# A change to a kernel

A Trainium2 kernel in raw Bass. Each change is traced through the code before it is run; then its result is given, and at the end why.

## The inputs

From the reference program:

~~~python
D_MODEL = 1024
BATCH = 1
SEQ = 2048
DEPTH = 1
CHUNK = 64
MIX_WIDTH = D_MODEL
ATTN_WIDTH = MIX_WIDTH // 2
SGU_WIDTH = MIX_WIDTH - ATTN_WIDTH
HEAD_DIM = 64
N_HEADS = ATTN_WIDTH // HEAD_DIM
KV_HEADS = 2
GQA_GROUP = N_HEADS // KV_HEADS
WINDOW = 128
WINDOW_CHUNKS = WINDOW // CHUNK
ROPE_THETA = 10000.0
SGU_BLOCK = 128
SGU_GROUPS = 4
SGU_GROUP_DIM = SGU_WIDTH // SGU_GROUPS
Q_DIM = N_HEADS * HEAD_DIM
KV_DIM = KV_HEADS * HEAD_DIM
IN_DIM = Q_DIM + 2 * KV_DIM + 2 * SGU_WIDTH
D_FF = int(math.ceil((8 * D_MODEL / 3) / 256) * 256)
NORM_EPS = 1e-6
NEG_INF = -1e30
kernel_name = "hymba_swa_sink_gmlp_sandwich_block"
_drawn_inputs = setup_inputs
def setup_inputs(seed: int = 0) -> dict:
    key = jax.random.key(seed)
    ks = jax.random.split(key, 18)
    f32 = jnp.float32
    def gain(k, n):
        return 1.0 + 0.05 * jax.random.normal(k, (DEPTH, n), f32)
    return {
        "x": jax.random.normal(ks[0], (BATCH, SEQ, D_MODEL), f32),
        "norm_mix_pre": gain(ks[1], D_MODEL),
        "norm_mix_post": gain(ks[2], D_MODEL),
        "w_in": jax.random.normal(ks[3], (DEPTH, D_MODEL, IN_DIM), f32) * D_MODEL ** -0.5,
        "attn_sinks": 0.5 * jax.random.normal(ks[4], (DEPTH, N_HEADS), f32),
        "sgu_ln_g": gain(ks[5], SGU_WIDTH),
        "sgu_ln_b": 0.02 * jax.random.normal(ks[6], (DEPTH, SGU_WIDTH), f32),
        "sgu_w": jax.random.normal(ks[7], (DEPTH, SGU_GROUPS, SGU_BLOCK, SGU_BLOCK), f32) * SGU_BLOCK ** -0.5,
        "sgu_b": 1.0 + 0.1 * jax.random.normal(ks[8], (DEPTH, SGU_GROUPS, SGU_BLOCK), f32),
        "norm_out_attn": gain(ks[9], ATTN_WIDTH),
        "norm_out_sgu": gain(ks[10], SGU_WIDTH),
        "w_out": jax.random.normal(ks[11], (DEPTH, MIX_WIDTH, D_MODEL), f32) * MIX_WIDTH ** -0.5,
        "norm_ffn_pre": gain(ks[12], D_MODEL),
        "norm_ffn_post": gain(ks[13], D_MODEL),
        "w_gate": jax.random.normal(ks[14], (DEPTH, D_MODEL, D_FF), f32) * D_MODEL ** -0.5,
        "w_up": jax.random.normal(ks[15], (DEPTH, D_MODEL, D_FF), f32) * D_MODEL ** -0.5,
        "w_down": jax.random.normal(ks[16], (DEPTH, D_FF, D_MODEL), f32) * D_FF ** -0.5,
    }
def setup_inputs(seed=0):
    import zlib
    import numpy as np
    out = dict(_drawn_inputs(seed))
    spreads = {}
    factors = {'attn_sinks': 8.0, 'sgu_ln_g': 3.015, 'sgu_ln_b': 7.019}
    for name, (base, spread) in spreads.items():
        noise = np.random.default_rng([zlib.crc32(name.encode()), seed]).standard_normal(out[name].shape)
        drawn = base * np.exp(spread * noise) if base else spread * noise
        out[name] = __import__('jax').numpy.asarray(drawn.astype(out[name].dtype))
    for name, factor in factors.items():
        out[name] = (out[name] * factor).astype(out[name].dtype)
    return out
~~~

## The kernel

This version passes the check below. Parts that the changes do not touch are left out, as marked.

~~~python
import numpy as np
import concourse.bass as bass
from concourse import mybir
F32 = mybir.dt.float32
F32R = mybir.dt.float32r
BF16 = mybir.dt.bfloat16
ALU = mybir.AluOpType
ACT = mybir.ActivationFunctionType
AX_X = mybir.AxisListType.X
P = 128
SEQ, D = 2048, 1024
KD = D // P
TILES = SEQ // P
# ... lines 14 to 21 left out
DFF = 2816
BLK = 1024
NB = SEQ // BLK
BT = BLK // P
BP = BT // 2
GW = 256
NG = DFF // GW
GROUPS = NB * NG
HK = KD // 2
Q = HK * P
ZQ = QKV // 2
NP = TILES // 2
# ... lines 34 to 40 left out
def build_kernel(nc, x, x_q, w_uv, w_qkv, w_out, w_gu, w_dn, gain_in, gain_out, post_mix, pre_ffn,
                 post_ffn, sinks, ln_g, ln_b, sgu_wt, sgu_bt, rope, out):
    mix_d = nc.dram_tensor("mix_d", (SEQ, D), F32).ap()
    hl_d = nc.dram_tensor("hl_d", (NP, P, 2, 7, Q), F32).ap()
    x1_d = nc.dram_tensor("x1_d", (SEQ, D), F32).ap()
    h2_d = nc.dram_tensor("h2_d", (NB, P, BP, 7, Q), F32).ap()
    act_d = nc.dram_tensor("act_d", (NB, P, 7, BP, NG, P), F32).ap()
    KB = 1024
    START = 1152
    def at(name, kb, shape, dt=F32):
        return nc.alloc_sbuf_tensor_at(name, [P] + list(shape), dt, offset=START + int(kb * KB))
    w_at = [168 - 16 * i for i in range(7)]
    wu_raw = [at(f"wu_raw{i}", kb + 8, [HK, SW]) for i, kb in enumerate(w_at)]
    wu_lo = [at(f"wu_lo{i}", kb + 8, [HK, SW], F32R) for i, kb in enumerate(w_at)]
    wu_hi = [at(f"wu_hi{i}", kb, [HK, SW], F32R) for i, kb in enumerate(w_at)]
    lb_raw = [at(f"lb_raw{i}", 30 * i, [8, Q]) for i in range(2)]
    lb_lo = [at(f"lb_lo{i}", 30 * i, [8, Q], F32R) for i in range(2)]
    lb_hi = [at(f"lb_hi{i}", 30 * i + 16, [7, Q], F32R) for i in range(2)]
    xs = [at(f"xs{i}", 60 + 4 * i, [D]) for i in range(2)]
    lng, lnb = at("lng", 68, [SW]), at("lnb", 70, [SW])
    bp1, bp5, bu2, bu3 = (at(n, 184 + 2 * i, [SW]) for i, n in enumerate(("bp1", "bp5", "bu2", "bu3")))
    bv12, bv21, bv22 = (at(n, 192 + 2 * i, [SW]) for i, n in enumerate(("bv12", "bv21", "bv22")))
# ... lines 63 to 66 left out
    squares1 = [at(f"squares1_{i}", 214 + 2 * i, [D], BF16) for i in range(2)]
    wu_b11, wu_b12, wu_b22 = (at(n, kb, [HK, SW]) for n, kb in (("wu_b11", 192), ("wu_b12", 206), ("wu_b22", 184)))
    wq_raw = [at(f"wq_raw{i}", kb + 6, [HK, ZQ]) for i, kb in enumerate(w_at)]
    wq_lo = [at(f"wq_lo{i}", kb + 6, [HK, ZQ], F32R) for i, kb in enumerate(w_at)]
    wq_hi = [at(f"wq_hi{i}", kb, [HK, ZQ], F32R) for i, kb in enumerate(w_at)]
    wq_in = {q: at(f"wq_in{q}", kb, [HK, ZQ]) for q, kb in ((B22, 8), (B21, 0), (B12, 60), (B11, 22))}
# ... lines 73 to 78 left out
    ap1, ap5, au2, au3 = (at(n, 184 + 1.5 * i, [ZQ]) for i, n in enumerate(("ap1", "ap5", "au2", "au3")))
# ... lines 80 to 92 left out
    wout_raw = [at(f"wout_raw{c}", kb, [D]) for c, kb in enumerate(raw_at)]
    wout_hi = [at(f"wout_hi{c}", kb, [D], F32R) for c, kb in enumerate(wo_hi_at)]
    wout_lo = [at(f"wout_lo{c}", kb, [D], F32R) for c, kb in enumerate(wo_lo_at)]
    mixT_hi = [at(f"mixT_hi{i}", 32 + 4 * i, [D], F32R) for i in range(2)]
    mixT_lo = [at(f"mixT_lo{i}", 40 + 4 * i, [D], F32R) for i in range(2)]
    mixin = [at(f"mixin{i}", 48 + 4 * i, [D]) for i in range(2)]
    xres = [at(f"xres{i}", 56 + 4 * i, [D]) for i in range(2)]
    ytmp = at("ytmp", 112, [D])
    quarters = at("quarters", 202, [8, Q])
    postm = at("postm", 188, [D])
# ... lines 103 to 109 stand in the diff
    t_at = [80, 32]
    t_raw = [at(f"t_raw{u}", kb, [8, Q]) for u, kb in enumerate(t_at)]
    t_lo = [at(f"t_lo{u}", kb, [8, Q], F32R) for u, kb in enumerate(t_at)]
    t_hi = [at(f"t_hi{u}", kb + 16, [7, Q], F32R) for u, kb in enumerate(t_at)]
    th = [at(f"th{i}", 184 + 2 * i, [512]) for i in range(2)]
    v12, v21, u2, u3, p1, p5, v22 = (at(n, 188 + 2 * i, [512]) for i, n in enumerate(("v12", "v21", "u2", "u3", "p1", "p5", "v22")))
    ac = at("ac", 202, [8, 512])
    sil = at("sil", 110, [4, 512])
    tb_hi_at, tb_lo_at = [0, 22], [80, 44]
    tb_raw = [at(f"tb_raw{i}", kb, [NG, 512]) for i, kb in enumerate(tb_lo_at)]
# ... lines 120 to 132 stand in the diff
        place[0] += (4 * int(np.prod(shape)) + 31) // 32 * 32 / KB
        return t
    ident = small("ident", P)
    gq, gcol_out = small("gq", 2 * KD), small("gcol_out", KD)
# ... lines 137 to 153 left out
    S = nc.alloc_psum_tensor("S", [P, 2, 512], F32)
# ... lines 155 to 158 left out
    GU = [[T0[:, :], T1[:, :], ZA[:, 0, :], ZA[:, 1, :]], [ZB[:, 0, :], ZB[:, 1, :], S[:, 0, :], S[:, 1, :]]]
    DN = [T0[:, :], T1[:, :]]
    BANK = (0, 1, 2, 3, 0, 1, 3)
    QB = [ZA[:, 0, 0:ZQ], ZA[:, 1, 0:ZQ], ZB[:, 0, 0:ZQ], ZB[:, 1, 0:ZQ]]
    sem = nc.alloc_semaphore
    def pair(name):
        return [sem(f"{name}{i}") for i in range(2)]
# ... lines 166 to 171 stand in the diff
    w_sum, w_hi_done, w_split = sem("w_sum"), sem("w_hi_done"), sem("w_split")
    hl_out, norm_step = sem("hl_out"), sem("norm_step")
    ssx_done, msx_ready, rstdx_ready = sem("ssx_done"), sem("msx_ready"), sem("rstdx_ready")
    in_done, in_copied, u2_first, u3_first = sem("in_done"), sem("in_copied"), sem("u2_first"), sem("u3_first")
# ... lines 176 to 190 left out
    wout_in = [sem(f"wout_in{c}") for c in range(KD)]
# ... lines 192 to 196 left out
    rstdy_ready, h2n_done, h2T_full = sem("rstdy_ready"), sem("h2n_done"), sem("h2T_full")
    quarter_done, sums_done = sem("quarter_done"), sem("sums_done")
# ... lines 199 to 202 left out
    prod_done, pcopy_done = sem("prod_done"), sem("pcopy_done")
# ... lines 204 to 218 left out
    def chunk(c):
        return slice(c * P, (c + 1) * P)
    def final_tile(f):
        return 2 * f + 1 if f < TILES // 2 else 2 * f - TILES
    def add_x1(e, f):
# ... lines 224 to 226 left out
        e.tensor_tensor(y[:, t, :], y[:, t, :], x1r[f % 2][:, :], ALU.add).then_inc(out_done, 1)
    def over_groups(e, body):
        for b in range(NB):
            body(b * NG, b, True, False)
            with e.Fori(1, NG - 1) as g:
                body(b * NG + g, b, False, False)
            body(b * NG + NG - 1, b, False, True)
    block = nc.Block()
    with block:
        @block.sync
        def _(e):
            e.dma_start(gq[:, :], gain_in).then_inc(gains_in, 16)
            def load_xq(j):
                if j >= 2:
                    e.wait_ge(in_done, 7 * (j - 1))
                if j >= 3:
                    e.wait_ge(hl_out, 64 * (j - 2))
                e.dma_start(lb_raw[j % 2][:, 0:4, :], x_q[NP - 1 - j, :, :, :]).then_inc(xq_in[j % 2], 16)
# ... lines 245 to 249 left out
            def store_hl(j, c):
                first, end = ((1, 4), (4, 8))[c]
                e.wait_ge(lsplit, 3 * j + (1, 3)[c])
                e.dma_start(hl_d[NP - 1 - j, :, 0, first - 1:end - 1, :],
                            lb_hi[j % 2][:, first - 1:end - 1, :].bitcast(F32)).then_inc(hl_out, 16)
                e.dma_start(hl_d[NP - 1 - j, :, 1, first - 1:end - 1, :],
                            lb_lo[j % 2][:, first:end, :].bitcast(F32)).then_inc(hl_out, 16)
            def store_mixB(j):
# ... lines 258 to 265 stand in the diff
            load_xq(1)
            load_xs(0)
            e.dma_start(sgu_w[:, :, :], sgu_wt).then_inc(consts, 16)
            for dst, src in ((sgub, sgu_bt), (sinkb, sinks), (lng, ln_g), (lnb, ln_b), (gcol_out, gain_out)):
                e.dma_start(dst[:, :], src).then_inc(consts, 16)
            load_xs(1)
            load_xq(2)
            load_xs(2)
            store_hl(1, 0)
            store_hl(1, 1)
# ... lines 276 to 286 stand in the diff
            load_wq(B12)
            e.wait_ge(in_done, 7 * (NP - 2) + 4)
            e.wait_ge(hl_out, 64 * (NP - 2))
            load_wq(B11)
# ... lines 291 to 313 left out
            def load_wout(c):
# ... lines 315 to 318 left out
                e.dma_start(wout_raw[c][:, :], w_out[chunk(c), :]).then_inc(wout_in[c], 16)
# ... lines 320 to 329 left out
            for j in range(NP - 1):
# ... lines 331 to 338 left out
                if j == 0:
                    e.dma_start(xa_raw[0][:, :, :], x_q[NP - 1, :, 0:2, :]).then_inc(xq_in[0], 16)
                    e.dma_start(xa_raw[1][:, :, :], x_q[NP - 1, :, 2:4, :]).then_inc(xq_in[1], 16)
# ... lines 342 to 368 left out
            def h2_store(j):
                e.wait_ge(sums_done, 4 * j + 4)
                e.dma_start(h2_d[j // BP, :, j % BP, :, :], quarters[:, 1:8, :]).then_inc(h2_out, 16)
            def load_s(b, i):
                e.dma_start(s_raw[i][:, :, :], h2_d[b, :, :, UP_PRODUCTS[i][0], :]).then_inc(s_in[i], 16)
            def load_t(n):
                if n >= 2:
                    e.wait_ge(prod_done, 7 * n - 8)
                e.dma_start(t_raw[n % 2][:, 0:4, :], w_gu[n // 2 % NG, n % 2, :, :, :]).then_inc(t_in[n % 2], 16)
            def act_store(g):
                e.wait_ge(act_sums, 4 * g + 4)
                e.dma_start(act_d[g // NG, :, :, :, g % NG, :].rearrange("p s t n -> p (s t) n"),
                            ac[:, 1:8, :].rearrange("p s (t n) -> p (s t) n", n=P)).then_inc(act_out, 16)
            def tile2(k):
                j, par = k // 2, k % 2
                if k == 1:
                    store_mixA(TILES - 1)
                if k + 3 < TILES:
# ... lines 387 to 406 stand in the diff
                    load_t(0)
                    e.wait_ge(h2_out, 16 * BP)
                    for i in range(3):
                        load_s(0, i)
            load_t(2)
            h2_store(TILES // 2 - 1)
            for g in range(GROUPS):
                if g:
                    load_t(2 * g + 1)
                    if g == NG:
                        e.wait_ge(prod_done, 14 * g)
                        load_s(1, 6)
                        load_t(2 * g + 2)
                    act_store(g - 1)
                if g and g != NG and g + 1 < GROUPS:
                    load_t(2 * g + 2)
                if g == NG - 1:
                    e.wait_ge(h2_out, 8 * TILES)
                    for i in range(6):
                        e.wait_ge(prod_done, 7 * (2 * g + 1) + i + 1)
                        load_s(1, i)
            half = [slice(0, 6), slice(6, NG)]
# ... lines 429 to 432 left out
            def load_sb(it):
# ... lines 434 to 436 left out
                e.dma_start(sb_raw[it % 2][:, :, :], act_d[m // BP, :, DOWN_PRODUCTS[i], m % BP, :, :])\
                    .then_inc(sb_in[it % 2], 16)
            def load_x1(f):
                if f >= 2:
                    e.wait_ge(out_done, f - 1)
                e.dma_start(x1r[f % 2][:, :], x1_d[rows(final_tile(f)), :]).then_inc(x1r_in[f % 2], 16)
            def store_out(f):
                t = final_tile(f)
                e.wait_ge(out_done, f + 1)
                e.dma_start(out[rows(t), :], y[:, t, :]).then_inc(out_stored, 16)
            e.wait_ge(prod_done, 7 * (2 * GROUPS - 1))
# ... lines 448 to 454 stand in the diff
                i, m = it // (TILES // 2), it % (TILES // 2)
                if it + 2 == BP:
                    e.wait_ge(act_out, 16 * GROUPS)
                if it + 2 < 7 * TILES // 2:
# ... lines 459 to 461 left out
                if it == 0:
                    act_store(GROUPS - 1)
# ... lines 464 to 495 left out
            for c, half in enumerate((slice(512, D), slice(0, 512))):
# ... lines 497 to 597 left out
                if f < TILES - 1:
                    add_x1(e, f)
        @block.scalar
        def _(e):
# ... lines 602 to 608 stand in the diff
                e.wait_ge(xq_in[j % 2], 16 * (j // 2) + 16)
                for kh in range(2):
                    for k in range(HK):
                        quads = q[:, 2 * kh:2 * kh + 2, k * P:(k + 1) * P]
                        ins = e.activation(quads, quads, ACT.Copy, scale=gq[:, 8 * kh + k:8 * kh + k + 1])
                ins.then_inc(xq_scaled, 1)
            def left_hi(j, c):
# ... lines 616 to 619 left out
                else:
                    e.wait_ge(xq_scaled, j + 1)
# ... lines 622 to 625 left out
                e.activation(lb_hi[b][:, first - 1:end - 1, :], lb_raw[b][:, first:end, :], ACT.Copy).then_inc(lhi_done, 1)
            def wu_hi_part(slot, src, ks=slice(0, HK)):
                e.activation(wu_hi[slot][:, ks, :], src[:, ks, :], ACT.Copy).then_inc(w_hi_done, 1)
            def stats_x(j):
# ... lines 630 to 636 left out
                e.activation(msx[:, :], ssx[:, :], ACT.Copy, scale=1.0 / D, bias=EPS).then_inc(msx_ready, 1)
# ... lines 638 to 804 left out
            def exps(k):
# ... lines 806 to 812 left out
                for h in range(NH):
                    e.activation(probs[:, chunk(h)], S[:, h // PAIRS, chunk(h % PAIRS)],
                                 ACT.Exp, bias=mneg[:, h:h + 1], scale=HD ** -0.5,
                                 accum_out=den[:, h:h + 1]).then_inc(exp_done, 1)
            def probs_half(k):
# ... lines 818 to 820 left out
                e.activation(probsT[:, 0:512], S[:, 0, :], ACT.Copy).then_inc(pTa_done, 1)
# ... lines 822 to 834 left out
            def again_hi(c):
                if c == 0:
                    e.wait_ge(xq_scaled, NP + 1)
# ... lines 838 to 848 left out
            def mix_squares(k):
# ... lines 850 to 856 left out
                e.activation(msm[:, par:par + 1], ssm[:, par:par + 1], ACT.Copy, scale=1.0 / D,
                             bias=EPS).then_inc(msm_ready, 1)
            def x1_squares(k):
                par = k % 2
                e.wait_ge(x1_done, k + 1)
                e.activation(squares2[:, :], xres[par][:, :], ACT.Square,
                             accum_out=ssy[:, par:par + 1]).then_inc(ssy_done, 1)
                e.wait_ge(ssy_done, k + 1)
                e.activation(msy[:, par:par + 1], ssy[:, par:par + 1], ACT.Copy, scale=1.0 / D,
                             bias=EPS).then_inc(msy_ready, 1)
# ... lines 867 to 920 left out
            x1_squares(0)
            squares_A(TILES - 1)
            def quarter_copies(k, j, odd, first=False):
                if not (odd or first):
                    e.wait_ge(h2_out, 16 * j)
                for i in range(2):
                    e.wait_ge(h2T_full, 2 * k + i + 1)
                    e.activation(quarters[:, (0, 3)[i] if odd else 1 + i, :], S[:, i, :], ACT.Copy)\
                        .then_inc(quarter_done, 1)
            def tile2(k, split):
                if k + 1 < TILES:
                    mix_hi(k + 1)
                if split == 1:
                    s_hi_part(0, 0)
                if split == 2:
                    s_hi_part(0, 1)
                    s_hi_part(0, 2)
# ... lines 938 to 945 stand in the diff
            def t_hi_parts(n, u):
                e.wait_ge(t_in[u], 8 * (n - u) + 16)
                if not isinstance(n, int) or n >= 2:
                    e.wait_ge(prod_done, 7 * n - 8)
                e.activation(t_hi[u][:, 0:3, :], t_raw[u][:, 1:4, :], ACT.Copy).then_inc(t_hi_done, 1)
                e.wait_ge(tsum_done, 4 * n + 2)
                e.activation(t_hi[u][:, 3:5, :], t_raw[u][:, 4:6, :], ACT.Copy).then_inc(t_hi_done, 1)
                e.wait_ge(tsum_done, 4 * n + 4)
# ... lines 954 to 989 stand in the diff
                if not (first and b == 0):
                    e.wait_ge(sil_done, 4 * g)
                tanh(1, GU[0][0])
                e.wait_ge(v12_done, n + 1)
# ... lines 994 to 998 left out
                copies(n + 1, 1)
                if not (last and b + 1 == NB):
                    t_hi_parts(n + 2, 0)
                if last and b + 1 < NB:
                    for i in range(4):
                        s_hi_part(b + 1, i)
            over_groups(e, group)
            half = [slice(0, 6), slice(6, NG)]
            def tb_hi_part(i, c):
                e.activation(tb_hi[i % 2][:, half[c], :], tb_raw[i % 2][:, half[c], :], ACT.Copy).then_inc(tb_hi_done, 1)
            def sb_hi_part(it):
# ... lines 1010 to 1012 left out
                e.activation(sb_hi[it % 2][:, :, :], sb_raw[it % 2][:, :, :], ACT.Copy).then_inc(sb_hi_done, 1)
            def squares(f):
# ... lines 1015 to 1020 left out
                e.activation(msf[:, c], ssf[:, c], ACT.Copy, scale=1.0 / D, bias=EPS).then_inc(msf_ready, 1)
# ... lines 1022 to 1025 left out
            for c in range(2):
                e.wait_ge(tb_in[c], 16)
                if c == 0:
                    e.wait_ge(prod_done, 7 * (2 * GROUPS - 1) + 2)
                tb_hi_part(0, c)
            e.wait_ge(prod_done, 7 * (2 * GROUPS - 1) + 3)
            sb_hi_part(0)
            for it in range(7 * TILES // 2):
                i, m = it // (TILES // 2), it % (TILES // 2)
                if it == 0:
                    e.wait_ge(prod_done, 7 * (2 * GROUPS - 1) + 4)
# ... lines 1037 to 1055 left out
            e.activation(msl[:, :], ssl[:, 1:2], ACT.Copy, scale=1.0 / D, bias=EPS).then_inc(ssl_done, 1)
            squares_half(0)
        @block.vector
        def _(e):
            def scale_xq(j):
                q = lb_raw[j % 2]
                e.wait_ge(xq_in[j % 2], 16 * (j // 2) + 16)
                if j == 0:
                    e.wait_ge(gains_in, 16)
                e.tensor_tensor(q[:, 0:4, :].rearrange("p q (k n) -> p (q k) n", n=P),
                                q[:, 0:4, :].rearrange("p q (k n) -> p (q k) n", n=P),
                                gq[:, :].unsqueeze(2).to_broadcast([P, 2 * KD, P]), ALU.mult).then_inc(xq_scaled, 1)
            def first_lo(c):
# ... lines 1069 to 1071 left out
                e.tensor_tensor(lb_lo[0][:, dst, :], lb_raw[0][:, src, :], lb_hi[0][:, hi, :].bitcast(F32),
                                ALU.subtract).then_inc(lsplit, 1)
            def left_sums(j):
                q = lb_raw[j % 2]
                e.wait_ge(xq_scaled, j + 1)
# ... lines 1077 to 1082 left out
            def left_lo(j, c):
# ... lines 1084 to 1087 left out
                e.tensor_tensor(lb_lo[b][:, first:end, :], lb_raw[b][:, first:end, :],
# ... lines 1089 to 1111 left out
            def gate(j, par):
# ... lines 1113 to 1118 left out
                for g in range(SG):
                    ins = e.scalar_tensor_tensor(out=sB[par][:, chunk(g)], in0=bank[:, chunk(g)], scalar=sgub[:, g:g + 1],
                                                 in1=gu[par][:, chunk(g)], op0=ALU.add, op1=ALU.mult)
                ins.then_inc(sB_done, 1)
            def norm_stats(j, par):
# ... lines 1124 to 1133 left out
                e.scalar_tensor_tensor(out=tn[par][:, :], in0=src[:, :], scalar=mv[:, par, 0:1], in1=lng[:, :],
                                       op0=ALU.subtract, op1=ALU.mult).then_inc(norm_step, 1)
            def normed(j, par):
# ... lines 1137 to 1143 left out
                e.scalar_tensor_tensor(out=vn[par][:, :], in0=tn[par][:, :], scalar=rstdv[:, par:par + 1], in1=lnb[:, :],
                                       op0=ALU.mult, op1=ALU.add).then_inc(vn_ready, 1)
# ... lines 1146 to 1191 left out
                    e.tensor_tensor(wq_raw[6][:, :, :], wq_in[B21][:, :, :], wq_r2[:, :, :],
                                    ALU.subtract).then_inc(w_sum, 1)
            def wq_lo_part(i):
                t = UP_PRODUCTS[i][1]
# ... lines 1196 to 1207 stand in the diff
            first_lo(2)
            wu_lo_part(5, wu_b22, 4)
            wu_sum(1)
            wu_sum(2)
# ... lines 1212 to 1300 left out
            def rope_products(k):
# ... lines 1302 to 1313 left out
                e.scalar_tensor_tensor(out=ropeA[:, :].rearrange("p (h d) -> p h d", d=32),
                                       in0=zr.rearrange("p (h d) -> p h d", d=32), scalar=r,
                                       in1=c[:, :, 0:32].to_broadcast([P, 20, 32]), op0=ALU.mult,
                                       op1=ALU.mult).then_inc(rope_mul, 1)
                zz = zr.rearrange("p (h t d) -> p h t d", t=2, d=32)
                rb = ropeB[:, :].rearrange("p (h t d) -> p h t d", t=2, d=32)
                for a in range(2):
                    e.scalar_tensor_tensor(out=rb[:, :, a, :], in0=zz[:, :, 1 - a, :], scalar=r,
                                           in1=c[:, :, 32 + 32 * a:64 + 32 * a].to_broadcast([P, 10, 32]),
                                           op0=ALU.mult, op1=ALU.mult).then_inc(rope_mul, 1)
# ... lines 1324 to 1331 left out
            def maxima(k):
                e.wait_ge(s_full, k + 1)
                first_q = S[0:CH, :, :].rearrange("p a (h n) -> p (a h) n", n=P)[:, :, CH:P]
# ... lines 1335 to 1337 left out
                e.tensor_reduce(mraw[:, :], S[:, :, :].rearrange("p a (h n) -> p (a h) n", n=P), AX_X,
                                ALU.max).then_inc(soft_step, 1)
                e.wait_ge(soft_step, 4 * k + 2)
                e.scalar_tensor_tensor(out=mtop[:, :], in0=mraw[:, :], scalar=HD ** -0.5, in1=sinkb[:, :],
                                       op0=ALU.mult, op1=ALU.max).then_inc(soft_step, 1)
                e.wait_ge(soft_step, 4 * k + 3)
                e.tensor_scalar(mneg[:, :], mtop[:, :], -1.0, None, ALU.mult).then_inc(soft_step, 1)
                e.tensor_tensor(dsink[:, :], sinkb[:, :], mtop[:, :], ALU.subtract).then_inc(soft_step, 1)
            def probs_half(k):
# ... lines 1347 to 1349 left out
                e.tensor_copy(probsT[:, 512:1024], S[:, 1, :]).then_inc(pTv_done, 1)
# ... lines 1351 to 1354 left out
            def attended(k):
# ... lines 1356 to 1359 left out
                e.tensor_tensor(aO[:, :].rearrange("p (h d) -> p h d", d=HD),
                                T0[:, :].rearrange("p (h d) -> p h d", d=HD),
                                rden[:, :].unsqueeze(2).to_broadcast([P, NH, HD]), ALU.mult).then_inc(aO_done, 1)
            def mix_A(k):
# ... lines 1364 to 1367 left out
                e.tensor_scalar(mixA[k % 2][:, :], aO[:, :], rsA[:, 0:1], None, ALU.mult).then_inc(mix_done, 1)
            def wout_lo_part(c):
                e.wait_ge(wout_hi_done, c + 1)
                e.scalar_tensor_tensor(out=wout_lo[c][:, :], in0=wout_raw[c][:, :], scalar=gcol_out[:, c:c + 1],
                                       in1=wout_hi[c][:, :].bitcast(F32), op0=ALU.mult,
# ... lines 1373 to 1379 left out
            def add_mix(k):
# ... lines 1381 to 1384 left out
                e.scalar_tensor_tensor(out=ytmp[:, :], in0=flat(M[par][:, :, :]), scalar=rstdm[:, par:par + 1],
                                       in1=postm[:, :], op0=ALU.mult, op1=ALU.mult).then_inc(y_done, 1)
# ... lines 1387 to 1389 left out
            def normed_x1(k):
# ... lines 1391 to 1394 left out
                e.scalar_tensor_tensor(out=h2n[:, :], in0=xres[par][:, :], scalar=rstdy[:, par:par + 1],
                                       in1=pref[:, :], op0=ALU.mult, op1=ALU.mult).then_inc(h2n_done, 1)
            def again_scale(i):
                e.wait_ge(xq_in[i], 16 * (NP // 2 + 1))
                q = xa_raw[i][:, :, :].rearrange("p q (k n) -> p (q k) n", n=P)
                g = gq[:, 8 * i:8 * i + 8].unsqueeze(2).to_broadcast([P, KD, P])
                ins = e.tensor_tensor(q, q, g, ALU.mult)
                if i:
                    ins.then_inc(xq_scaled, 1)
            def again_sums():
                q = lb_raw[0]
                e.wait_ge(in_done, 7 * (2 * NP - 2))
                e.wait_ge(xq_scaled, NP + 1)
# ... lines 1408 to 1410 left out
            def again_rest():
                q = lb_raw[0]
# ... lines 1413 to 1495 left out
            def pair_sums(j):
                e.wait_ge(quarter_done, 4 * j + 4)
# ... lines 1498 to 1506 left out
            def tile2(k, split):
                if k + 1 < TILES:
                    mix_lo(k + 1)
                if split == 1:
                    s_lo_part(0, 0)
                if split == 2:
                    s_lo_part(0, 1)
                    s_lo_part(0, 2)
                if split == 3:
# ... lines 1516 to 1521 stand in the diff
            def s_lo_part(b, i):
                e.wait_ge(s_hi_done, 7 * b + i + 1)
                e.tensor_tensor(s_lo[i][:, :, :], s_raw[i][:, :, :], s_hi[i][:, :, :].bitcast(F32),
                                ALU.subtract).then_inc(s_split, 1)
            def t_sums(n, u):
# ... lines 1527 to 1532 left out
                if not isinstance(n, int) or n >= 2:
                    e.wait_ge(prod_done, 7 * n - 7)
                e.wait_ge(tsum_done, 4 * n + 3)
                e.tensor_tensor(t[:, R4, :], t[:, B21, :], t[:, R2, :], ALU.subtract).then_inc(tsum_done, 1)
            def t_lo_parts(n, u):
                e.wait_ge(tsum_done, 4 * n + 4)
                for c, (first, end) in enumerate(((1, 4), (4, 6), (6, 8))):
# ... lines 1540 to 1544 left out
            def chain(n, u, g):
                e.wait_ge(prod_done, 7 * n + 3)
                e.wait_ge(pcopy_done, 2 * n + 1)
                e.tensor_tensor(u2[:, :], GU[u][2], p1[:, :], ALU.add).then_inc(u2_done, 1)
                e.wait_ge(prod_done, 7 * n + 4)
# ... lines 1550 to 1560 left out
            def upper(n, u):
                e.wait_ge(prod_done, 7 * n + 6)
                e.tensor_tensor(v12[:, :], GU[u][1], u2[:, :], ALU.add).then_inc(v12_done, 1)
            def lower(n, u):
                e.wait_ge(prod_done, 7 * n + 7)
                e.tensor_tensor(v21[:, :], GU[u][3], u2[:, :], ALU.add).then_inc(v21_done, 1)
            def silu(count, slot, i, src):
                e.wait_ge(th_done, count)
                e.scalar_tensor_tensor(out=sil[:, slot, :], in0=th[i][:, :], scalar=1.0, in1=src,
                                       op0=ALU.add, op1=ALU.mult).then_inc(sil_done, 1)
            def gated(slot, src):
                e.scalar_tensor_tensor(out=ac[:, slot, :], in0=sil[:, slot, :], scalar=0.5, in1=src,
                                       op0=ALU.mult, op1=ALU.mult).then_inc(act_done, 1)
            def gated_start(g):
# ... lines 1575 to 1577 left out
                e.wait_ge(prod_done, 14 * g + 12)
# ... lines 1579 to 1589 left out
                e.wait_ge(act_sums, 4 * g + 1)
                e.tensor_tensor(ac[:, 5, :], ac[:, 4, :], ac[:, 1, :], ALU.subtract).then_inc(act_sums, 1)
                e.wait_ge(act_sums, 4 * g + 3)
                e.tensor_tensor(ac[:, 7, :], ac[:, 2, :], ac[:, 5, :], ALU.subtract).then_inc(act_sums, 1)
            def group(g, b, first, last):
# ... lines 1595 to 1602 stand in the diff
                    e.wait_ge(v21_done, n)
                else:
                    lower(n - 1, 1)
                    gated_end(g - 1)
                if not first:
# ... lines 1608 to 1614 stand in the diff
                t_lo_parts(n + 1, 1)
                if begin:
                    pair_sums(TILES // 2 - 1)
                if first and not begin:
                    gated_end(g - 1)
                if begin:
# ... lines 1621 to 1639 left out
                if switch:
                    s_lo_part(b + 1, 0)
                    s_lo_part(b + 1, 1)
                if begin:
# ... lines 1644 to 1647 left out
                if switch:
                    s_lo_part(b + 1, 2)
                    s_lo_part(b + 1, 3)
                upper_end(g)
                if switch:
                    lower(n + 1, 1)
                    s_lo_part(b + 1, 4)
# ... lines 1655 to 1657 left out
            half = [slice(0, 6), slice(6, NG)]
# ... lines 1659 to 1662 left out
            def sb_lo_part(it):
                e.wait_ge(sb_hi_done, it + 1)
                e.tensor_tensor(sb_lo[it % 2][:, :, :], sb_raw[it % 2][:, :, :], sb_hi[it % 2][:, :, :].bitcast(F32),
# ... lines 1666 to 1704 left out
            def drain(it):
                i, m = it // (TILES // 2), it % (TILES // 2)
                low, high = slice(0, 512), slice(512, D)
# ... lines 1708 to 1727 left out
            def weigh(half):
                e.wait_ge(yf_done, TILES - 1)
                e.tensor_tensor(postf[:, half], y[:, TILES - 2, half], postf[:, half], ALU.mult).then_inc(tail_done, 1)
            def scale_out(f):
                t = final_tile(f)
                e.wait_ge(rstdf_ready, f + 1)
                e.scalar_tensor_tensor(out=y[:, t, :], in0=y[:, t, :], scalar=rstdf[:, f % 2:f % 2 + 1],
                                       in1=postf[:, :], op0=ALU.mult, op1=ALU.mult).then_inc(yf_done, 1)
            for it in range(7 * TILES // 2):
# ... lines 1737 to 1740 left out
                if it == TILES // 2:
                    e.wait_ge(act_out, 16 * GROUPS)
# ... lines 1743 to 1748 left out
                if it == 7 * TILES // 2 - 1:
                    weigh(slice(512, D))
# ... lines 1751 to 1755 left out
            e.scalar_tensor_tensor(out=msf[:, 1:2], in0=ssl[:, 0:1], scalar=1.0 / D, in1=msl[:, :],
                                   op0=ALU.mult, op1=ALU.add).then_inc(msf_ready, 1)
            e.wait_ge(x1r_in[1], 8 * TILES)
            e.wait_ge(rstdf_ready, TILES)
            for c, half in enumerate((slice(512, D), slice(0, 512))):
                e.wait_ge(tail_done, c + 1)
                e.scalar_tensor_tensor(out=y[:, TILES - 2, half], in0=postf[:, half], scalar=rstdf[:, 1:2],
                                       in1=x1r[1][:, half], op0=ALU.mult, op1=ALU.add).then_inc(out_done, 1)
        @block.tensor
        def _(e):
# ... lines 1766 to 1769 left out
            def filler(out_ap, count):
                for _ in range(count):
                    e.transpose(out_ap, ident[:, :], ident[:, :])
            def uv_first():
# ... lines 1774 to 1793 left out
                for slot, split, lefts, banks in ((6, 3, (0, 3), (c12, c22)), (5, 4, (1, 2), (c12, c22)),
                                                  (4, 5, (1, 2), (c11, c21))):
                    e.wait_ge(w_split, split)
# ... lines 1797 to 1836 left out
            def spatial(j, par):
# ... lines 1838 to 1848 left out
                for g in range(SG):
                    ins = e.matmul(bank[:, chunk(g)], sgu_w[:, g, :], vn[par][:, chunk(g)], start=True, stop=True)
                ins.then_inc(g_full, 1)
            e.wait_ge(pool_consts, 3)
            filler(S[:, 0, chunk(0)], 60)
# ... lines 1854 to 1894 left out
            def turn_qk(k):
# ... lines 1896 to 1901 left out
                for i in range(PAIRS):
                    ins = e.transpose(T0[:, chunk(i)], qrot[:, chunk(i)], ident[:, :])
                ins.then_inc(q_full, 1)
                e.transpose(T1[:, 0:P], krot[:, :], ident[:, :]).then_inc(k_full, 1)
            def scores(k):
# ... lines 1907 to 1914 left out
                for i in range(PAIRS):
                    for half, window in enumerate((kA[k % 2], kB)):
                        for kv in range(KVH):
                            r = slice(kv * HD, (kv + 1) * HD)
                            ins = e.matmul(S[half * CH:(half + 1) * CH, kv, chunk(i)],
# ... lines 1920 to 1922 left out
            def turn_probs(k):
                for i in range(2):
                    e.wait_ge(exp_done, 9 * k + 5 + 4 * i)
                    for c in range(4):
                        ins = e.transpose(S[:, i, chunk(c)], probs[:, chunk(4 * i + c)], ident[:, :])
                    ins.then_inc(pT_full, 1)
            def weighted(k):
# ... lines 1930 to 1937 left out
                for h in range(NH):
                    kv = h // PAIRS
                    for half, vals in enumerate((vA[k % 3], vB[k % 2])):
# ... lines 1941 to 1944 left out
            def mix_transposes(k):
# ... lines 1946 to 1953 left out
                for i in range(2):
                    for c in range(4):
                        ins = e.transpose(T[i][:, chunk(c)], mixin[k % 2][:, chunk(4 * i + c)], ident[:, :])
                    ins.then_inc(mixT_full, 1)
            def out_units(k, first, end):
# ... lines 1959 to 1969 left out
                for unit in range(first, end):
                    c, a = unit // 2, unit % 2
                    w = slice(a * 512, (a + 1) * 512)
                    if k == 0 and a == 0:
# ... lines 1974 to 1979 stand in the diff
                qkv_product(0, i)
                if i in (2, 4):
                    spatial(NP - 1, 1 - i // 4)
            for j in range(NP - 1):
# ... lines 1984 to 2026 left out
            def h2_transposes(k, first=False):
                e.wait_ge(h2n_done, k + 1)
                if not first:
                    e.wait_ge(quarter_done, 2 * k)
                for i in range(2):
                    for c in range(4):
                        ins = e.transpose(S[:, i, chunk(c)], h2n[:, chunk(4 * i + c)], ident[:, :])
# ... lines 2034 to 2036 left out
            for k in range(2, TILES):
                if k + 1 < TILES:
                    mix_transposes(k + 1)
                out_units(k, 0, 2 * KD)
                h2_transposes(k - 1)
            def up_half(n, g, u, first, begin):
                for i, (s, t) in enumerate(UP_PRODUCTS):
                    if not begin and i == 0:
                        e.wait_ge((sil_done, act_done)[u], 4 * g - 2)
                    if not begin and i in (1, 3):
                        e.wait_ge((v12_done, v21_done)[i // 2], n - 1)
                    if first and not begin and u == 1 and i == 0:
# ... lines 2049 to 2057 stand in the diff
                        e.wait_ge(y_done, TILES)
                    if begin and i == 2:
                        if u:
                            e.wait_ge(quarter_done, 2 * TILES)
                        else:
# ... lines 2063 to 2067 left out
                    bank = GU[u][i if i < 4 else (0, 1, 3)[i - 4]]
                    for k in range(HK):
                        w = slice(k * P, (k + 1) * P)
                        hi, lo = t_hi[u][:, t - 1, w], t_lo[u][:, t, w]
                        e.matmul(bank, hi, s_hi[i][:, :, w], start=i < 4 and k == 0, stop=False, skip_group_check=True)
# ... lines 2073 to 2079 stand in the diff
                up_half(2 * g, g, 0, first, begin)
                up_half(2 * g + 1, g, 1, first, begin)
            for b in range(NB):
                group(b * NG, b, True, False)
                with e.Fori(1, NG) as g:
                    group(b * NG + g, b, False, False)
            def down(it, par, first):
# ... lines 2087 to 2089 left out
                for k in range(NG):
                    ins = three(DN[par], sb_hi[par][:, k, :], sb_lo[par][:, k, :], tb_hi_of[:, k, :],
                                tb_lo_of[:, k, :], k == 0, k == NG - 1)
                ins.then_inc(dn_done, 1)
            e.wait_ge(sil_done, 4 * GROUPS)
# ... lines 2095 to 2108 left out
def kernel(x, norm_mix_pre, norm_mix_post, w_in, attn_sinks, sgu_ln_g, sgu_ln_b, sgu_w, sgu_b,
# ... lines 2110 to 2112 left out
    def cols(*v):
        return np.concatenate([np.asarray(a)[0] for a in v]).reshape(KD, P).T
# ... lines 2115 to 2117 left out
    def quads(w):
        w = np.asarray(w)[0].reshape(2, HK, P, NG, 2, P).transpose(3, 2, 0, 4, 1, 5)
# ... lines 2120 to 2122 left out
    arrays = {
        "x": np.asarray(x)[0],
        "x_q": np.asarray(x)[0].reshape(NP, 2, P, 2, HK, P).transpose(0, 5, 1, 3, 4, 2)
# ... lines 2126 to 2129 left out
        "w_dn": np.asarray(w_down)[0].reshape(NG, 2, P, 2, 512).transpose(1, 3, 2, 0, 4),
# ... lines 2131 to 2140 left out
    out = nc.dram_tensor("out", (SEQ, D), F32, kind="ExternalOutput").ap()
    build_kernel(nc, out=out, **args)
    r = run_bass_kernel_spmd(nc, [arrays], core_ids=[0])
    return r.results[0]["out"].reshape(1, SEQ, D)
~~~

## The check

Each version is built for the chip and then run in the instruction-level simulator with its race detector on. The run must end, and the outputs must be finite and agree with the reference within bounds. A version can fail by a data race, a semaphore race, a deadlock, NaN or inf, wrong values, a read of memory that it has not written, or a refusal by the build. The simulator fills memory that was never written with NaN and refuses most reads of bytes that still belong to an earlier tile. The race detector takes semaphore waits and drains, with what follows from them, as order. Queue order serves between TensorE's matmuls and transposes, except in the row-tile case below; on another engine it does not order a compute instruction's write after an earlier compute instruction's read, whatever the distance. It also counts as data races, when nothing orders them, two engines on one PSUM bank and 32-partition quadrant, reads included; two matmuls from different row tiles of one tiling mode into one bank and quadrant; and two Pool instructions in which different Q7 cores both read or both write the same 16 partitions, the cores being counted from each operand's start partition. A wait on an engine's compute instruction covers its earlier compute instructions. Most reads of SBUF or PSUM bytes last written under another tensor's name are refused, padding included.

## Change 1, to the kernel above

~~~diff
--- before.py
+++ after.py
@@ -103,7 +103,7 @@
     pref = at("pref", 184, [D])
     h2n = at("h2n", 116, [D])
     squares2 = at("squares2", 200, [D], BF16)
-    s_at = [0, 16, 64, 120, 136, 152, 168]
+    s_at = [0, 16, 64, 168, 152, 120, 136]
     s_raw = [at(f"s_raw{i}", kb + 8, [BP, Q]) for i, kb in enumerate(s_at)]
     s_hi = [at(f"s_hi{i}", kb, [BP, Q], F32R) for i, kb in enumerate(s_at)]
     s_lo = [at(f"s_lo{i}", kb + 8, [BP, Q], F32R) for i, kb in enumerate(s_at)]
@@ -120,13 +120,13 @@
     tb_sub = [at(f"tb_sub{i}", kb, [NG, 512]) for i, kb in enumerate(tb_hi_at)]
     tb_hi = [at(f"tb_hi{i}", kb, [NG, 512], F32R) for i, kb in enumerate(tb_hi_at)]
     tb_lo = [at(f"tb_lo{i}", kb, [NG, 512], F32R) for i, kb in enumerate(tb_lo_at)]
-    sb_raw = [at(f"sb_raw{i}", kb, [NG, P]) for i, kb in enumerate((102, 131))]
-    sb_hi = [at(f"sb_hi{i}", kb, [NG, P], F32R) for i, kb in enumerate((66, 120))]
-    sb_lo = [at(f"sb_lo{i}", kb + 5.5, [NG, P], F32R) for i, kb in enumerate((66, 120))]
+    sb_raw = [at(f"sb_raw{i}", kb, [NG, P]) for i, kb in enumerate((102, 130))]
+    sb_hi = [at(f"sb_hi{i}", kb, [NG, P], F32R) for i, kb in enumerate((66, 119))]
+    sb_lo = [at(f"sb_lo{i}", kb + 5.5, [NG, P], F32R) for i, kb in enumerate((66, 119))]
     y = at("y", 144, [TILES, D])
     postf = at("postf", 208, [D])
     squares3 = at("squares3", 212, [D], BF16)
-    x1r = [at(f"x1r{i}", 112 + 4 * i, [D]) for i in range(2)]
+    x1r = [at(f"x1r{i}", 110 + 4 * i, [D]) for i in range(2)]
     place = [218.0]
     def small(name, *shape):
         t = at(name, place[0], shape)
@@ -166,6 +166,7 @@
     gains_in, consts, posts, post_in = sem("gains_in"), sem("consts"), sem("posts"), sem("post_in")
     cs_in = sem("cs_in")
     xq_in, xs_in = pair("xq_in"), pair("xs_in")
+    xq_half, half_scaled, wout_half = sem("xq_half"), sem("half_scaled"), sem("wout_half")
     w_in_loaded, b11_rest = [sem(f"w_in_loaded{i}") for i in range(4)], sem("b11_rest")
     id_zero, pool_consts = sem("id_zero"), sem("pool_consts")
     xq_scaled, lsum_done, lhi_done, lsplit = sem("xq_scaled"), sem("lsum_done"), sem("lhi_done"), sem("lsplit")
@@ -258,8 +259,9 @@
                 for i, par in enumerate((1, 0)):
                     e.wait_ge(mix_done, 2 * j + i + 1)
                     e.dma_start(mix_d[rows(2 * (NP - 1 - j) + par), AW:D], sB[par][:, :]).then_inc(mixB_out[par], 16)
-            load_xq(0)
+            e.dma_start(lb_raw[0][:, 0:2, :], x_q[NP - 1, :, 0:2, :]).then_inc(xq_half, 16)
             e.dma_start(wu_b11[:, 0:2, :], w_uv[2, :, 0:2, :]).then_inc(w_in_loaded[B11], 16)
+            e.dma_start(lb_raw[0][:, 2:4, :], x_q[NP - 1, :, 2:4, :]).then_inc(xq_in[0], 16)
             e.dma_start(wu_b11[:, 2:4, :], w_uv[2, :, 2:4, :]).then_inc(b11_rest, 16)
             for dst, q in ((wu_b12, B12), (wu_b22, B22), (wu_raw[4], B21)):
                 e.dma_start(dst[:, :, :], w_uv[q, :, :, :]).then_inc(w_in_loaded[q], 16)
@@ -276,11 +278,15 @@
             load_xs(3)
             for j in range(2, NP - 1):
                 load_xq(j + 1)
+                if j == 2:
+                    store_hl(j, 0)
+                    store_hl(j, 1)
                 store_mixB(j - 2)
                 if j + 2 < NP:
                     load_xs(j + 2)
-                store_hl(j, 0)
-                store_hl(j, 1)
+                if j > 2:
+                    store_hl(j, 0)
+                    store_hl(j, 1)
             def load_wq(q):
                 e.dma_start(wq_in[q][:, :, :], w_qkv[q, :, :, :]).then_inc(w_in_loaded[q], 16)
             e.wait_ge(ssx_done, TILES)
@@ -387,20 +393,25 @@
                     load_mix(k + 3)
                 if k == TILES - 1:
                     e.wait_ge(mm2_full, TILES)
-                    load_s(0, 3)
-                    load_s(0, 4)
-                    load_t(1)
                     load_s(0, 5)
                     load_s(0, 6)
+                    load_t(1)
                 e.wait_ge(x1_done, k + 1)
                 e.dma_start(x1_d[rows(k), :], xres[par][:, :]).then_inc(x1_out[par], 16)
                 if k:
-                    if par == 0:
+                    if par == 0 and k < TILES - 2:
                         h2_store(j - 1)
+                    if k == TILES - 2:
+                        e.wait_ge(wout_half, 1)
+                        load_s(0, 3)
                     if k < TILES - 1:
                         e.wait_ge(h2n_done, k)
                         e.wait_ge(x1_out[1 - par], 16 * (j + par))
                         e.dma_start(xres[1 - par][:, :], x[rows(k + 1), :]).then_inc(xres_in[1 - par], 16)
+                    if k == TILES - 2:
+                        e.wait_ge(wout_half, 2)
+                        load_s(0, 4)
+                        h2_store(j - 1)
             for k in range(TILES):
                 tile2(k)
                 if k == 9:
@@ -448,7 +459,7 @@
             load_tb(0, 0, 0, 0)
             load_tb(0, 0, 0, 1)
             load_sb(0)
-            e.wait_ge(prod_done, 7 * (2 * GROUPS - 1) + 5)
+            e.wait_ge(prod_done, 7 * (2 * GROUPS - 1) + 6)
             load_sb(1)
             e.wait_ge(prod_done, 14 * GROUPS)
             for it in range(7 * TILES // 2):
@@ -602,7 +613,7 @@
             def first_hi(c):
                 dst, src = ((0, slice(1, 2)), (3, slice(0, 1)), (1, slice(2, 4)))[c]
                 n = src.stop - src.start
-                e.wait_ge(xq_scaled, 1)
+                e.wait_ge(half_scaled if c < 2 else xq_scaled, 1)
                 e.activation(lb_hi[0][:, dst:dst + n, :], lb_raw[0][:, src, :], ACT.Copy).then_inc(lhi_done, 1)
             def scale_xq(j):
                 q = lb_raw[j % 2]
@@ -938,8 +949,9 @@
                 if split == 3:
                     t_hi_parts(0, 0)
                 mix_squares(k)
-                quarter_copies(k - 1, k // 2, k % 2 == 0, k == 1)
-                x1_squares(k)
+                if split < 4:
+                    quarter_copies(k - 1, k // 2, k % 2 == 0, k == 1)
+                    x1_squares(k)
             def s_hi_part(b, i):
                 e.wait_ge(s_in[i], 16 * b + 16)
                 e.activation(s_hi[i][:, :, :], s_raw[i][:, :, :], ACT.Copy).then_inc(s_hi_done, 1)
@@ -954,36 +966,46 @@
                 e.activation(t_hi[u][:, 5:7, :], t_raw[u][:, 6:8, :], ACT.Copy).then_inc(t_hi_done, 1)
             for k in range(1, TILES):
                 tile2(k, k - TILES + 5)
-            def copies(n, u):
+            def copy1(n, u):
                 e.wait_ge(prod_done, 7 * n + 1)
                 if not isinstance(n, int) or n:
                     e.wait_ge(u2_done, n)
                 e.activation(p1[:, :], GU[u][0], ACT.Copy).then_inc(pcopy_done, 1)
+            def copy5(n, u):
                 e.wait_ge(prod_done, 7 * n + 2)
                 if not isinstance(n, int) or n:
                     e.wait_ge(v22_done, n)
                 e.activation(p5[:, :], GU[u][1], ACT.Copy).then_inc(pcopy_done, 1)
+            def copies(n, u):
+                copy1(n, u)
+                copy5(n, u)
             def tanh(i, src):
                 e.activation(th[i][:, :], src, ACT.Tanh, scale=0.5).then_inc(th_done, 1)
             def group(g, b, first, last):
                 n = 2 * g
-                if first and b == 0:
+                begin = first and b == 0
+                if begin:
                     s_hi_part(0, 3)
+                    copy1(n, 0)
+                    x1_squares(TILES - 1)
                     s_hi_part(0, 4)
-                    e.wait_ge(h2n_done, TILES)
-                if first and b:
-                    for i in range(4, 7):
-                        s_hi_part(b, i)
-                copies(n, 0)
-                if first and b == 0:
+                    copy5(n, 0)
+                    quarter_copies(TILES - 2, TILES // 2 - 1, False)
                     s_hi_part(0, 5)
                     s_hi_part(0, 6)
                     quarter_copies(TILES - 1, 0, True)
                     for p in range(2):
                         e.wait_ge(x1_out[p], 8 * TILES)
+                else:
+                    if first:
+                        for i in range(4, 7):
+                            s_hi_part(b, i)
+                    copies(n, 0)
                 t_hi_parts(n + 1, 1)
                 e.wait_ge(v22_done, n + 1)
-                if not (first and b == 0):
+                if begin:
+                    e.wait_ge(h2n_done, TILES)
+                else:
                     e.wait_ge(sil_done, 4 * g - 1)
                 tanh(0, v22[:, :])
                 e.wait_ge(prod_done, 7 * n + 5)
@@ -1196,12 +1218,16 @@
                 src = wq_in[t] if t < R3 else {R1: wq_r1, R2: wq_r2}[t] if t in (R1, R2) else wq_raw[i]
                 e.wait_ge(w_hi_done, 9 + i + 1)
                 e.tensor_tensor(wq_lo[i][:, :, :], src[:, :, :], wq_hi[i][:, :, :].bitcast(F32), ALU.subtract).then_inc(w_split, 1)
-            e.wait_ge(xq_in[0], 16)
+            def first_scale(h):
+                q = lb_raw[0][:, 2 * h:2 * h + 2, :].rearrange("p q (k n) -> p (q k) n", n=P)
+                return e.tensor_tensor(q, q, gq[:, 8 * h:8 * h + 8].unsqueeze(2).to_broadcast([P, KD, P]), ALU.mult)
+            e.wait_ge(xq_half, 16)
             e.wait_ge(gains_in, 16)
-            xq0 = lb_raw[0][:, 0:4, :].rearrange("p q (k n) -> p (q k) n", n=P)
-            e.tensor_tensor(xq0, xq0, gq[:, :].unsqueeze(2).to_broadcast([P, 2 * KD, P]), ALU.mult).then_inc(xq_scaled, 1)
+            first_scale(0).then_inc(half_scaled, 1)
             first_lo(0)
             first_lo(1)
+            e.wait_ge(xq_in[0], 16)
+            first_scale(1).then_inc(xq_scaled, 1)
             wu_lo_part(0, wu_b11, 1, slice(0, 2))
             wu_lo_part(0, wu_b11, 2, slice(2, 4))
             wu_lo_part(6, wu_b12, 3)
@@ -1516,6 +1542,8 @@
                     t_sums(0, 0)
                     t_lo_parts(0, 0)
                 add_mix(k)
+                if split == 4:
+                    s_lo_part(0, 3)
                 if k % 2 == 0:
                     pair_sums(k // 2 - 1)
                 normed_x1(k)
@@ -1595,8 +1623,8 @@
                 n = 2 * g
                 begin, switch, final = first and b == 0, last and b + 1 < NB, last and b + 1 == NB
                 if begin:
-                    s_lo_part(0, 3)
                     s_lo_part(0, 4)
+                    s_lo_part(0, 5)
                 elif first:
                     s_lo_part(b, 5)
                     s_lo_part(b, 6)
@@ -1608,7 +1636,6 @@
                     t_sums(n + 1, 1)
                 chain(n, 0, g)
                 if begin:
-                    s_lo_part(0, 5)
                     s_lo_part(0, 6)
                 if first:
                     t_sums(n + 1, 1)
@@ -1974,6 +2001,8 @@
                         e.wait_ge(wout_split, c + 1)
                     ins = three(M[par][:, a, :], mixT_hi[par][:, chunk(c)], mixT_lo[par][:, chunk(c)],
                                 wout_hi[c][:, w], wout_lo[c][:, w], c == 0, c == KD - 1)
+                    if k == TILES - 1 and c in (3, 4) and a == 1:
+                        ins.then_inc(wout_half, 1)
                 if end == 2 * KD:
                     ins.then_inc(mm2_full, 1)
             for i in range(7):
@@ -2049,9 +2078,6 @@
                         filler(GU[1][0][:, 0:P], 20)
                     if i < 3:
                         e.wait_ge(t_split, 3 * n + i + 1)
-                    if begin and u == 0 and i == 3:
-                        e.wait_ge(quarter_done, 2 * (TILES - 1))
-                        filler(S[:, 0, chunk(0)], 24)
                     if first and u == 0:
                         e.wait_ge(s_split, 7 * (0 if begin else 1) + i + 1)
                     if begin and i == 0 and u:
@@ -2073,7 +2099,7 @@
                         e.matmul(bank, hi, s_lo[i][:, :, w], start=False, stop=False, skip_group_check=True)
                         ins = e.matmul(bank, lo, s_hi[i][:, :, w], start=False, stop=k == HK - 1, skip_group_check=True)
                     ins.then_inc(prod_done, 1)
-                    if begin and u == 0 and i == 3:
+                    if begin and u == 0 and i == 5:
                         h2_transposes(TILES - 1)
             def group(g, b, first, last):
                 begin = first and b == 0
~~~

### Trace

1. The hunks, in order.
- `s_at`: slots 3 to 6 move to 168, 152, 120, 136 KiB.
- `sb_raw[1]` moves to 130, `sb_hi[1]` to 119, `sb_lo[1]` to 124.5; `x1r` moves to 110 and 114.
- New semaphores `xq_half`, `half_scaled`, `wout_half`.
- The first `x_q` load becomes two halves.
- `store_hl(2, ·)` goes before `store_mixB(0)`.
- SP `tile2`: `load_s(0,3)`, `load_s(0,4)` and `h2_store(6)` are rearranged in k = 14; `load_s(0,5)`, `load_s(0,6)`, `load_t(1)` stay in k = 15.
- `load_sb(1)` waits for +6 instead of +5.
- `first_hi` waits on `half_scaled` for c < 2.
- ACT `tile2(15)` gives its quarter copies and `x1_squares` to group 0; `copies` is split; the `h2n_done` wait moves.
- DVE scales the first quads in two halves.
- DVE runs `s_lo_part(0,3)` in tile 15, and parts 4 and 5 before `chain`.
- PE increments `wout_half`, loses the `quarter_done` wait and filler at i = 3, and runs `h2_transposes(15)` after i = 5.

2. Addresses. Each s slot is `[4, 512]` fp32, 8 KiB, so hi plus raw take 16 KiB: s3 168..184, s4 152..168, s5 120..136, s6 136..152. They are disjoint and stop at `pref` (184). `sb_hi[1]` is 119..124.5, `sb_lo[1]` 124.5..130, `sb_raw[1]` 130..135.5. Does `sb_raw[1]` land on a live operand? It lies in `s_lo5` (128..136) only. Product i = 5 of the last half is the sixth, and `7 * (2 * GROUPS - 1) + 6` counts exactly that. The old +5 would be too early; the hunk raised it. `sb_hi[1]` is written only after the load lands, so s5 is free. Its byte range 119..120 is old `h2n`, last read by the transposes of group 0.

3. `x1r` now covers 110..118, all of `sil`, slot 0 included, and ends below 119. SP loads `x1r` after the `act_store(GROUPS - 1)` of trip it = 0 in its printed place; that waits `act_sums` 4*GROUPS, and the DVE sums read `ac` after the gated products that read `sil`. The exact `load_x1` call is in omitted lines, but slots 1 to 3 of `sil` lay under the old `x1r` as well.

4. First halves. Quads 0:2 raise `xq_half` to 16 and quads 2:4 raise `xq_in[0]` to 16, one DMA per semaphore, so no mixed count as the Trainium skill's DMA page warns of. The later `load_xq(2)` brings `xq_in[0]` to 32, as `16 * (j // 2) + 16` expects. DVE scales quads 0,1 with `gq` columns 0..7 and quads 2,3 with 8..15; the old flat 16 columns split the same way.

5. Can `first_lo(0)` and `first_lo(1)` damage quads 2,3 before they are scaled? `lb_lo[0]` shares bytes with `lb_raw[0]`. Their destinations are in omitted lines; `store_hl` pairs hi index k with lo index k+1, which for hi 0 and 3 means lo 1 and 4. That misses quads 2 and 3. `first_hi` for c = 0, 1 reads quads 1 and 0, covered by `half_scaled` 1; c = 2 reads 2:4 and waits `xq_scaled` 1. Readers elsewhere that wait `xq_scaled` also get the earlier half, since a wait on an engine's compute instruction covers its earlier compute instructions. `first_scale(1)` needs only the DMA, and `first_lo(1)` before it needs only ACT work gated by the first half: no cycle shows.

6. `store_hl(2)` early. SP at j = 2 now waits `lsplit` 7 and 9 before `store_mixB(0)`. Does DVE reach the third split of pair 2 without mixB of pair 0? A gate of pair 1 would need `sB` stored. `spatial` for pair j runs inside the product of pair j+1 in the printed ending, and lefts are double buffered; so the split of pair 2 plausibly precedes `gate(1)`. The DVE loop is omitted, so this stays unproved. It is not contradicted by a printed line.

7. SP at k = 14. After `x1_done` 15 it waits `wout_half` 1, raised by PE in `out_units(15)` at c = 3, a = 1. Needs of that unit: `mixin` 15 (loaded at k = 12), `mix_hi(15)` and `mix_lo(15)`, which open ACT and DVE `tile2(14)`. None needs `xres` of tile 15, which SP loads later. PE before it runs `h2_transposes(13)`, needing `h2n_done` 14 and `quarter_done` 26; the copies of tile 12 need `h2_out` 96, from `h2_store(5)` at k = 12. No cycle. Then `h2_store(6)` waits `sums_done` 28, from `pair_sums(6)` in DVE tile 14. Matmuls complete in program order, so the two increments do mean that weights c ≤ 3 and c ≤ 4 are consumed. Which weights lie at 168 and 152 is omitted.

8. Tile 15 to group 0, as a dependence chain.
- DVE: `add_mix(15)`, then `s_lo_part(0,3)` needing `s_hi_done` 4.
- ACT: `mix_squares(15)`, `s_hi_part(0,3)` (load issued in k = 14), `copy1` needing product 1.
- PE: product 1 uses s0 and t0, ready from tiles 12 to 14, after `h2_transposes(14)` needing `h2n_done` 15 and `quarter_done` 28, both met in tile 14.
- ACT: `x1_squares(15)` gives `msy`, so DVE `normed_x1(15)` can finish, then `s_lo` 4 and 5.
- ACT: `copy5` (product 2), `quarter_copies(14)` needing `h2_out` 112, which is seven stores, 0 to 6: met by step 7.
- PE: i = 5 needs `s_split` 6, placed before `chain`; then `h2_transposes(15)` needs `h2n_done` 16 and `quarter_done` 30. Both come without product 7.
- ACT: `s_hi` 5 and 6, `quarter_copies(15)`. DVE: `chain`, whose printed waits stop at product 4, then `s_lo` 6; PE i = 6 follows.
Counts 4, 5, 6, 7 on `s_hi_done` and `s_split` stay in index order.

9. The moved waits. Removing `quarter_done` 30 at i = 3 also removes the filler, the only write to S there; `h2_transposes` carries its own `quarter_done` 2*15. So S is not rewritten during the ACT copies, which keeps the bank rule of the Trainium skill's PSUM page.

10. `h2n_done` 16 formerly preceded `t_hi_parts(1,1)`. `t_hi[1]` spans 48..62 and overlaps `xres`, 56..64, read by `normed_x1(15)`. Is that read unordered now? `quarter_copies(15)` waits `h2T_full` 32, PE raises that after its own `h2n_done` 16: ordered transitively. The `x1_out` waits still cover the DMA reads, and `x1_squares` waits its own `ssy_done`. `th` (184..188) lies on `pref`; the wait now sits directly before `tanh(0)`.

11. `p1` (196) and `p5` (198) are now written before `h2n_done` 16. `squares2` is 200..202, `postm` ends at 192, `quarters` starts at 202; no printed phase-two buffer is hit. `v22` shares 200 with `squares2`, but DVE passes `normed_x1(15)`, hence `rstdy_ready` 16, first. `sil` over `h2n` follows `th_done`, which follows the transposes.

12. Weighing: no printed line gives a fault. The riskiest new access is the write of `t_hi[1]` over `xres` with its direct wait removed, closed by `e.wait_ge(h2T_full, 2 * k + i + 1)`. Left open are the omitted weight addresses under s3 and s4, and the DVE order around `store_hl(2)`. The forecast is that the version passes.

Verdict before the run: it passes the check (chance of passing: 77 in 100).

### Result

The version passed the check.

## Why change 1 passed

A near version failed with a data race:

~~~text
RaceCondition: Single-core race (core 0)
WRITE(sb_raw1_240) without proper synchronization with prior op READ(s_hi5_205) which is PE instruction #6919, but this WRITE is only synchronized with PE instructions through #6916. The current op is SDMA packets on HWDGE queue of SP (qSPDynamicHW) engines 0,1,2,3,4,5,6,7,8,9,10,11,12,13,14,15 (#260 on engine 0).
Prior Instruction I-10597 :  PE Matmult out=[dt.float32@ZB_set+512:[[1024, 128], [1, 512]]] in=[dt.float32r@s_hi5_205_set:[[2048, 128], [512, 4], [1, 128]], dt.float32r@t_lo1_217_set+512:[[4096, 128], [1, 128]]] start_tensor_calc=False stop_tensor_calc=False tile_size=(128, 128) tile_position=(0, 0) 
[cut]
~~~

From that version to this one:

~~~diff
--- before.py
+++ after.py
@@ -104,5 +104,5 @@
     h2n = at("h2n", 116, [D])
     squares2 = at("squares2", 200, [D], BF16)
-    s_at = [0, 16, 64, 168, 152, 136, 120]
+    s_at = [0, 16, 64, 168, 152, 120, 136]
     s_raw = [at(f"s_raw{i}", kb + 8, [BP, Q]) for i, kb in enumerate(s_at)]
     s_hi = [at(f"s_hi{i}", kb, [BP, Q], F32R) for i, kb in enumerate(s_at)]
@@ -121,11 +121,11 @@
     tb_hi = [at(f"tb_hi{i}", kb, [NG, 512], F32R) for i, kb in enumerate(tb_hi_at)]
     tb_lo = [at(f"tb_lo{i}", kb, [NG, 512], F32R) for i, kb in enumerate(tb_lo_at)]
-    sb_raw = [at(f"sb_raw{i}", kb, [NG, P]) for i, kb in enumerate((102, 131))]
-    sb_hi = [at(f"sb_hi{i}", kb, [NG, P], F32R) for i, kb in enumerate((66, 120))]
-    sb_lo = [at(f"sb_lo{i}", kb + 5.5, [NG, P], F32R) for i, kb in enumerate((66, 120))]
+    sb_raw = [at(f"sb_raw{i}", kb, [NG, P]) for i, kb in enumerate((102, 130))]
+    sb_hi = [at(f"sb_hi{i}", kb, [NG, P], F32R) for i, kb in enumerate((66, 119))]
+    sb_lo = [at(f"sb_lo{i}", kb + 5.5, [NG, P], F32R) for i, kb in enumerate((66, 119))]
     y = at("y", 144, [TILES, D])
     postf = at("postf", 208, [D])
     squares3 = at("squares3", 212, [D], BF16)
-    x1r = [at(f"x1r{i}", 112 + 4 * i, [D]) for i in range(2)]
+    x1r = [at(f"x1r{i}", 110 + 4 * i, [D]) for i in range(2)]
     place = [218.0]
     def small(name, *shape):
@@ -460,5 +460,5 @@
             load_tb(0, 0, 0, 1)
             load_sb(0)
-            e.wait_ge(prod_done, 7 * (2 * GROUPS - 1) + 5)
+            e.wait_ge(prod_done, 7 * (2 * GROUPS - 1) + 6)
             load_sb(1)
             e.wait_ge(prod_done, 14 * GROUPS)
~~~

The tightest place is `load_sb(1)`, which overwrites up-projection operands before the last product has run. In this version s5 starts at 120, so `s_lo5` is 128..136 KiB. `sb_raw1` at 130 occupies 130..135.5, inside `s_lo5` alone; s6 starts at 136. `s_lo5` is last read by product i = 5, the sixth of the half, and `e.wait_ge(prod_done, 7 * (2 * GROUPS - 1) + 6)` counts it.

In the near version s5 started at 136, `sb_raw1` covered 131..136.5, and the wait was +5, which ends with product i = 4. The shared 136..136.5 is row 0, columns 0 to 127 of `s_hi5`, which among the products only k = 0 of product i = 5 reads. The message agrees: the write is ordered through #6916, likely the last matmul of i = 4, while #6919, reading `s_hi5` with `t_lo1`, is the third matmul of k = 0.

The near version's `sb_raw1` also overlapped `s_lo6` (128..136), which the seventh product reads, so +6 alone would not have sufficed there (not run). Swapping s5 with s6 and moving `sb_raw1` to 130 removed that overlap.

The rule, from the code and message: a DMA must be ordered, by a wait that counts it or otherwise by waits and drains and what follows from them, after the last product that reads any byte it overwrites.

On a chip. No chip run of this version is shown, and a pass in the simulator leaves that open.

The trace in hindsight. The forecast was right. Step 2 decided it: it placed `sb_raw[1]` in `s_lo5` only, counted the sixth product and noted that +5 would be too early, which is the near version's fault. Step 10's transitive order through `h2T_full` 32 also recounts correctly. 

Step 6 rested on left-out DVE lines, and step 7 left the weight addresses under s3 and s4 open; step 3 leaned on an unseen `load_x1` call. The pass settles for the simulator that the early `store_hl(2)` does not deadlock and that `wout_half` releases those bytes in time.

To carry over. When buffers are re-placed so that a DMA lands on operands of a running product series, compute the byte overlap with every operand slot, edges included, and check that the DMA's wait counts, or what follows from waits and drains covers, the last product reading any overlapped slot.
